# A change to a kernel

A Trainium2 kernel in raw Bass. Each change is traced through the code before it is run; then its result is given, and at the end why.

## The inputs

From the reference program:

~~~python
D_MODEL = 1024
BATCH = 1
SEQ = 512
DEPTH = 1
FOURIER_GROUPS = 4
FOURIER_WIDTH = D_MODEL // 2
FOURIER_GROUP_DIM = FOURIER_WIDTH // FOURIER_GROUPS
MLA_HEADS = 8
QK_NOPE_DIM = 64
QK_ROPE_DIM = 32
V_HEAD_DIM = (D_MODEL // 2) // MLA_HEADS
Q_LORA_RANK = 384
KV_LORA_RANK = 256
Q_BLOCK = 128
ROPE_THETA = 10000.0
D_FF = 2816
NORM_EPS = 1e-6
N_ADA = 9
W_IN_COLS = FOURIER_WIDTH + Q_LORA_RANK + KV_LORA_RANK + QK_ROPE_DIM + 2 * D_MODEL
SPLIT_1 = FOURIER_WIDTH
SPLIT_2 = SPLIT_1 + Q_LORA_RANK
SPLIT_3 = SPLIT_2 + KV_LORA_RANK
SPLIT_4 = SPLIT_3 + QK_ROPE_DIM
HEAD_DIM = 64
NSA_HEADS = 8
NSA_KV = 2
DSA_HEADS = 8
IDX_HEADS = 4
IDX_DIM = 64
CMP_LEN = 32
CMP_STRIDE = 16
CMP_HIDDEN = 2 * HEAD_DIM
SLC_LEN = 64
SLC_TOPN = 16
WIN = 512
DSA_TOPK = 256
D_FF_2 = 4 * D_MODEL
D_MIX = (NSA_HEADS + DSA_HEADS) * HEAD_DIM
EPS = 1e-6
SLC_Q_BLOCK = 16
NEG = -1e30
NSA_COLS = [NSA_HEADS * HEAD_DIM] + [NSA_KV * HEAD_DIM] * 6 + [NSA_HEADS * 3]
D_IN = sum(IN_COLS)
def setup_inputs(seed=0):
    out = dict(first_inputs(seed))
    for name, value in second_inputs(seed + 1).items():
        if name != "x":
            out[name + "_2"] = value
    return out
def setup_inputs(seed=0):
    import zlib
    import numpy as np
    out = dict(_drawn_inputs(seed))
    spreads = {}
    factors = {'ada_b': 4.127,
     'ffn1_norm': 8.0,
     'mix_norm': 8.0,
     'q_norm': 8.0,
     'w_q_up': 8.0,
     'kv_norm': 8.0,
     'w_kv_up': 4.817,
     'w_mla_out': 4.517,
     'ffn2_norm': 8.0,
     'b_ada_2': 3.469,
     'g_pre_mix_2': 4.467,
     'g_post_mix_2': 8.0,
     'g_pre_ffn_2': 8.0,
     'g_post_ffn_2': 8.0,
     'cmp_pe_k_2': 8.0,
     'cmp_pe_v_2': 56.514,
     'cmp_w1_k_2': 3.105,
     'cmp_w2_k_2': 3.165}
    for name, (base, spread) in spreads.items():
        noise = np.random.default_rng([zlib.crc32(name.encode()), seed]).standard_normal(out[name].shape)
        drawn = base * np.exp(spread * noise) if base else spread * noise
        out[name] = __import__('jax').numpy.asarray(drawn.astype(out[name].dtype))
    for name, factor in factors.items():
        out[name] = (out[name] * factor).astype(out[name].dtype)
    return out
~~~

## The kernel

This version passes the check below. Parts that the changes do not touch are left out, as marked.

~~~python
from contextlib import ExitStack
import numpy as np
import concourse.bass as bass
from concourse import mybir
F32 = mybir.dt.float32
F32R = mybir.dt.float32r
I32 = mybir.dt.int32
ALU = mybir.AluOpType
ACT = mybir.ActivationFunctionType
AX = mybir.AxisListType.X
P = 128
D = 1024
T = 512
NC = D // P
# ... lines 15 to 20 left out
NSA_HEADS, NSA_KV, HD = 8, 2, 64
IDX_HEADS = 4
CMP_LEN, CMP_STRIDE = 32, 16
N_CMP = (T - CMP_LEN) // CMP_STRIDE + 1
TOPK = min(256, T // 4)
NEG = -1e30
TAKEN = -3e38
# ... lines 28 to 35 left out
I2 = dict(qn=0, kc=512, vc=640, ks=768, vs=896, kw=1024, vw=1152, gl=1280, qd=1304, kd=1816, vd=1880,
# ... lines 37 to 51 left out
W_CMP = W_IN2 + 11
W_OUT2 = W_CMP + 4
# ... lines 54 to 65 left out
def constants():
# ... lines 67 to 76 left out
    k[:, K_CAUSAL:K_CAUSAL + T] = np.where(np.arange(T)[None, :] <= p + T - P, 0, NEG)
    for qc in range(NQ):
        n = np.arange(32)[None, :]
        seen = (n * CMP_STRIDE + CMP_LEN - 1 <= qc * P + p) & (n < N_CMP)
        k[:, K_CADD + 32 * qc:K_CADD + 32 * qc + 32] = np.where(seen, 0, NEG)
# ... lines 82 to 92 left out
def build(nc, a, out, debug=None):
# ... lines 94 to 96 left out
    def place(name, shape, dt=F32, at=None):
        n = 4 * int(np.prod(shape[1:]))
        if at is None:
            at = used[0]
            used[0] += -(-n // 32) * 32
        return nc.alloc_sbuf_tensor_at(name, shape, dt, offset=at)
    def sem(name):
        return ctx.enter_context(nc.semaphore(name))
# ... lines 105 to 108 left out
    h_hi = place("h_hi", [P, NC, T], F32R)
    h_lo = place("h_lo", [P, NC, T], F32R)
# ... lines 111 to 121 left out
    tt = place("tt", [P, 2, T])
# ... lines 123 to 126 left out
    def at(kb):
        assert arena + kb * KB <= end, kb
        return int(arena + kb * KB)
# ... lines 130 to 159 left out
    qn = place("qn", [P, 4, T], at=at(0))
    ks = place("ks", [P, 2, T], at=at(8))
    kw = place("kw", [P, 2, T], at=at(12))
    qd = place("qd", [P, 4, T], at=at(16))
    kd = place("kd", [P, T], at=at(24))
    v2 = place("v2", [P, NQ, 320], at=at(26))
    score = place("score", [P, 1152], at=at(31))
# ... lines 167 to 174 stand in the diff
    vcmp = place("vcmp", [P, 2, 64], at=at(63))
    w2sb = place("w2sb", [P, 3, 64], at=at(63.5))
# ... lines 177 to 182 stand in the diff
    kc = place("kc", [P, T + CMP_STRIDE], at=at(76))
    vc = place("vc", [P, T + CMP_STRIDE], at=at(78.25))
    qi = place("qi", [P, 2, T], at=at(80.5))
    ki = place("ki", [P, T], at=at(84.5))
    relu = place("relu", [P, 2, T], at=at(86.5))
    small2 = place("small2", [P, 64], at=at(90.5))
    y2 = place("y2", [P, NC, T], at=at(64))
# ... lines 190 to 194 left out
    ps = ctx.enter_context(nc.psum_tensor("ps", [P, 8, 512], F32))
    B_ADA, B_NORM, B_NORM2 = 4, 5, 6
    raw_in = [sem("raw_in0"), sem("raw_in1")]
    hi_done = sem("hi_done")
    split_done = sem("split_done")
    tile_used = sem("tile_used")
    x_in, kst_in, vec_in, pos_in, w2_in = sem("x_in"), sem("kst_in"), sem("vec_in"), sem("pos_in"), sem("w2_in")
    set_up = sem("set_up")
    x_tr, vec_tr, vec_ready, c_ready = sem("x_tr"), sem("vec_tr"), sem("vec_ready"), sem("c_ready")
    ada_in = [sem("ada_in0"), sem("ada_in1")]
    ada_summed, ada_mm, mod_read, fac_ready = sem("ada_summed"), sem("ada_mm"), sem("mod_read"), sem("fac_ready")
    dve_step, act_step, pool_step = sem("dve_step"), sem("act_step"), sem("pool_step")
    x_ready, y_ready = sem("x_ready"), sem("y_ready")
    n_sq, n_acc, n_sum, n_std, n_rb = (sem(f"norm_{s}") for s in ("sq", "acc", "sum", "std", "rb"))
    l_sq, l_acc, l_sum, l_std, l_rb = (sem(f"lat_{s}") for s in ("sq", "acc", "sum", "std", "rb"))
    h_t, h_hi_done, h_lo_done = sem("h_t"), sem("h_hi_done"), sem("h_lo_done")
    l_t, l_hi_done, l_lo_done = sem("l_t"), sem("l_hi_done"), sem("l_lo_done")
    ffn = [{s: sem(f"ffn{i}_{s}") for s in ("gu", "silu", "hid", "down")} for i in (1, 2)]
    f3 = {s: sem(f"ffn3_{s}") for s in ("up", "relu", "sq", "hid", "down")}
    win_mm, win_hi, win_free = sem("win_mm"), sem("win_hi"), sem("win_free")
    ang, tab_ready, sin_done = sem("ang"), sem("tab_ready"), sem("sin_done")
    rp_mm, rp_raw, rp_rot, rp_out = sem("rp_mm"), sem("rp_raw"), sem("rp_rot"), sem("rp_out")
    kv_mm, kv_ev, kr_copied = sem("kv_mm"), sem("kv_ev"), sem("kr_copied")
    at_s, at_nm, at_exp, at_p, at_tr, at_ev, at_pv = (sem(f"at_{s}") for s in ("s", "nm", "exp", "p", "tr", "ev", "pv"))
    o_hi_done, o_lo_done = sem("o_hi_done"), sem("o_lo_done")
    gate_mm, gate_done, yb_mm, yb_read, yb_sum, yb_hi, yb_lo = (
        sem(s) for s in ("gate_mm", "gate_done", "yb_mm", "yb_read", "yb_sum", "yb_hi", "yb_lo"))
    wo_mm = sem("wo_mm")
# ... lines 223 to 228 stand in the diff
    wo2_mm = sem("wo2_mm")
    ident = kst[:, K_ID:K_ID + P]
    block = ctx.enter_context(nc.Block())
    def w2d(w):
        return w.rearrange("o (k p) m -> p (o k) m", p=P)
    def tile_plan():
        t = {}
# ... lines 236 to 260 left out
        t[W_IN2 + 1] = parts(("kd", HD), ("kd", HD), ("ki", HD), ("ki", HD))
# ... lines 262 to 266 left out
        for j, name in enumerate(("ks", "kw")):
            t[W_IN2 + 7 + j] = parts(*(((name, HD * g), HD) for g in (0, 0, 1, 1)))
        t[W_IN2 + 9] = whole(w_in2[:, :, I2["qd"]:I2["qd"] + 256])
        t[W_IN2 + 10] = whole(w_in2[:, :, I2["qd"] + 256:I2["qd"] + 512])
        for j, name in enumerate(("cmp_w1_k_2", "cmp_w1_v_2")):
            src = a[name].rearrange("o (l d) j -> d (o l) j", d=HD)
            for u in range(2):
                part = src[:, 16 * u:16 * u + 16, :]
                t[W_CMP + 2 * j + u] = [(part, 0, P, 0), (part, 0, P, HD)], 16, P
# ... lines 276 to 293 left out
    def signal(ins, s, i, per, tiles=1):
        ins.then_inc(tile_used, tiles) if i % per == per - 1 else ins.then_inc(s, 1)
    def wait_product(eng, s, i, per, n0, tiles=1, before=0):
        if i % per == per - 1:
            eng.wait_ge(tile_used, n0 + (i // per + 1) * tiles)
# ... lines 299 to 302 left out
    def wait_rot2(eng, i):
        if ROT2[i][1]:
            eng.wait_ge(tile_used, ROT2[i][0] + 1)
        else:
            eng.wait_ge(rp_mm, 6 + sum(1 - last for _, last in ROT2[:i + 1]))
    @block.sync
    def _(sp):
# ... lines 310 to 334 left out
        for i in range(2):
# ... lines 336 to 365 left out
            else:
                for n in range(W_IN2, W_FFN3):
                    load_tile(n)
                    if n == W_CMP:
# ... lines 370 to 389 left out
    def _(pool):
        def split(n, kc, cols, i=0, per=0, first=False, rows=P):
            size = kc * cols
            src, hi, lo = (t[0:rows, n % 2, 0:size] for t in (raw, w_hi, w_lo))
            pool.wait_ge(raw_in[n % 2], i * (8 * per) + arrived[n])
            if not first:
                pool.wait_ge(tile_used, i * per + (n - 1))
            pool.tensor_tensor(hi[:, 0:8], src[:, 0:8], ones[:, 0:8], ALU.mult)
            hi_rest, src_rest = hi[:, 8:size], src[:, 8:size]
            pool.tensor_scalar(hi_rest, src_rest, 1.0, 1.0, ALU.mult, ALU.mult).then_inc(hi_done, 1)
            pool.wait_ge(hi_done, i * per + (n + 1))
            pool.tensor_tensor(lo, src, hi.bitcast(F32), ALU.subtract).then_inc(split_done, 1)
# ... lines 402 to 428 left out
    def half_of(t, h, c=None):
        r = HD * (h % 2)
        return t[r:r + HD] if c is None else t[r:r + HD, c]
    def causal_mask(qc):
        return kst[:, K_CAUSAL + T - P * (qc + 1):K_CAUSAL + T]
    SCORE_AT = [None, 0, 256, 640]
    def dsa_mask(qc):
        return causal_mask(0) if qc == 0 else score[:, SCORE_AT[qc]:SCORE_AT[qc] + P * (qc + 1)]
    def block2_units():
        units = []
        for h in range(NSA_HEADS):
            g = h // (NSA_HEADS // NSA_KV)
            for b, k in enumerate((ks, kw)):
                units.append(dict(
                    q=(lambda h, qc: half_of(qn, h, h // 2)[:, P * qc:P * qc + P]),
                    k=(lambda h, n, k=k, g=g: half_of(k, h, g)[:, 0:n]), h=h,
                    width=lambda qc: P * (qc + 1), mask=causal_mask, scale=HD ** -0.5,
                    gate=(lambda qc, h=h, b=b: gsig[:, qc, 3 * h + 1 + b:3 * h + 2 + b]),
                    v=(lambda h, c, b=b, g=g: v2[:, c, P * b + HD * g:P * b + HD * g + HD]), causal=True,
                    first=b == 0, last=b == 1, cmp=g if b == 0 else None))
        for h in range(8):
            units.append(dict(
                q=(lambda h, qc: half_of(qd, h, h // 2)[:, P * qc:P * qc + P]),
                k=(lambda h, n: half_of(kd, h)[:, 0:n]), h=h,
                width=lambda qc: P * (qc + 1), mask=dsa_mask, scale=HD ** -0.5, gate=None,
                v=(lambda h, c: v2[:, c, 256:320]), causal=True, first=True, last=True, cmp=None))
        return units
    ATT = [dict(units=mla_units(), t0=0, u0=0, c0=0, pt=pt1, p=p1, small=small1),
# ... lines 457 to 461 left out
    def _(pe):
        def mm3(o, wh, wl, xh, xl, start, stop):
            pe.matmul(o, wh, xh, start=start, stop=False)
            pe.matmul(o, wh, xl, start=False, stop=False)
            return pe.matmul(o, wl, xh, start=False, stop=stop)
        def group(o, n, kc, cols, c0, m, xh, xl, k0=0, start=True, stop=True):
            wh, wl = slot(w_hi, n, kc, cols), slot(w_lo, n, kc, cols)
            for k in range(kc):
                last = mm3(o, wh[:, k, c0:c0 + m], wl[:, k, c0:c0 + m], xh[:, k0 + k], xl[:, k0 + k],
# ... lines 471 to 502 left out
        def run_ffn(i):
# ... lines 504 to 506 left out
            for half, (n0, it0, iters) in enumerate(halves):
# ... lines 508 to 512 left out
                with pe.Fori(0, iters) as it:
                    for u in range(2):
# ... lines 515 to 520 left out
                        last.then_inc(tile_used, 1)
# ... lines 522 to 527 left out
                with pe.Fori(0, 2) as jj:
                    for jo in range(2):
                        pe.wait_ge(x_ready, jj * 4 + (x0 + 2 * jo - 2))
                        for u in range(2):
# ... lines 532 to 536 left out
                            last.then_inc(tile_used, 1)
# ... lines 538 to 548 left out
        for j, outs in enumerate((((0, P), (P, P)), ((0, P), (P, P)), ((0, P), (64, QK)), ((0, P), (P, P)), ((0, P), (P, P)))):
            n = W_MIX + j
            pe.wait_ge(split_done, n + 1)
            for c0, m in outs:
                last = win_group(g, n, NC, plan[n][2], c0, m, h_hi, h_lo)
# ... lines 554 to 561 left out
        for gr in range(4):
            for sp2 in range(2):
                pe.wait_ge(win_free, g - 3)
                if sp2 == 0:
                    pe.wait_ge(win_free, 7 + gr)
                for c in range(2):
                    s = slice(P * (2 * sp2 + c), P * (2 * sp2 + c) + P)
                    last = mm3(ps[:, g % 4, 256 * c:256 * c + 256], u_hi[:, gr, s], u_lo[:, gr, s], ch, cl, True, True)
# ... lines 570 to 572 left out
        for gr in range(4):
            pe.wait_ge(win_free, max(g - 3, 18))
            for j in range(2):
                th, tl = slot(w_hi, W_DFT_S + j, 4, T), slot(w_lo, W_DFT_S + j, 4, T)
                for c in range(NQ):
                    lo = (a_lo_0, a_lo_1)[c // 2][:, c % 2, gr, P * j:P * j + P]
                    last = mm3(ps[:, g % 4], a_hi[:, c, gr, P * j:P * j + P], lo, th[:, c], tl[:, c],
                               j == 0 and c == 0, j == 1 and c == NQ - 1)
            signal(last, win_mm, gr, 4, tiles=2)
# ... lines 582 to 591 left out
        def rot(r, lhs, rows, src):
            pe.wait_ge(rp_raw, r + 1)
            if r >= 2:
                pe.wait_ge(rp_out, r - 1)
            pe.matmul(ps[0:rows, 2 + r % 2], lhs, src[0:rows, r % 2], start=True, stop=True).then_inc(rp_rot, 1)
# ... lines 597 to 615 left out
        for c in range(NQ):
            i = MLA_HEADS + c
            pe.wait_ge(kv_ev, i - 2)
            for k in range(2):
                s = slice(P * c, P * c + P)
                last = mm3(ps[:, 5 + i % 3], ln_hi[:, 3 + k, s], ln_lo[:, 3 + k, s],
                           vh[:, k, :, NOPE:P], vl[:, k, :, NOPE:P], k == 0, k == 1)
            signal(last, kv_mm, i, MLA_HEADS + NQ)
        def attention(att):
            units, t0, u0, pt = att["units"], att["t0"], att["u0"], att["pt"]
# ... lines 626 to 634 left out
            def transposes(t):
# ... lines 636 to 639 left out
                for c in range(x["width"](qc) // P):
                    last = pe.transpose(ps[:, B_T[t % 2], P * c:P * c + P],
                                        att["p"][:, t % 3, P * c:P * c + P], ident)
                last.then_inc(at_tr, 1)
            def values(u):
                x = units[u]
                h = x["h"]
                r = HD * (h % 2)
                pair = pairs_done(units, u - 1) if u else 0
                o = ps[r:r + HD, B_O[pair % 2]]
                pe.wait_ge(at_ev, t0 + 4 * u + 4)
                if x["first"] and h % 2 == 0 and pair >= 2:
                    pe.wait_ge(o_lo_done, att["c0"] + pair - 1)
# ... lines 653 to 670 left out
        pe.wait_ge(rp_out, 9)
        pe.wait_ge(kv_ev, MLA_HEADS + NQ)
        pe.wait_ge(kr_copied, 8)
        attention(ATT[0])
        for i in range(16):
# ... lines 676 to 680 left out
            last = group(ps[:, i % 4], n, NC, 256, P * (i % 2), P, h_hi, h_lo)
# ... lines 682 to 690 left out
        for i in range(8):
# ... lines 692 to 695 left out
            signal(group(ps[:, i % 4], n, NC, 256, P * (i % 2), P, h_hi, h_lo), wo_mm, i, 2)
# ... lines 697 to 708 left out
        def proj(n, half):
            i = 9 + r[0]
            pe.wait_ge(rp_raw, i - 1)
            signal(group(ps[:, i % 2], n, NC, 256, P * half, P, h_hi, h_lo), rp_mm, half, 2)
# ... lines 713 to 727 left out
        for c in range(NQ):
            s = slice(P * c, P * c + P)
            for j, (cols, c0) in enumerate(((256, 0), (92, 256))):
# ... lines 731 to 733 left out
                for k in range(NC):
                    last = mm3(ps[:, 6 + c % 2, c0:c0 + cols], h_hi[:, k, s], h_lo[:, k, s], th[:, k], tl[:, k],
                               k == 0, k == NC - 1)
            signal(last, nat_mm, c, NQ, tiles=2)
        pe.wait_ge(rp_out, 9 + 4)
# ... lines 739 to 754 left out
        pe.wait_ge(ix_relu, 11)
        group(ps[:, 6], n, NC, 256, P, P, h_hi, h_lo).then_inc(tile_used, 1)
        for j in range(4):
            next_tile(W_IN2 + 7 + j)
            for c in range(2):
                proj(W_IN2 + 7 + j, c)
        flush()
# ... lines 762 to 782 stand in the diff
                             start=True, stop=True)
        last.then_inc(cm_kv, 1)
        pe.wait_ge(cm_kv_ev, 1)
        pe.wait_ge(rp_out, 9 + 17)
        for qc in range(NQ):
            if qc >= 2:
                pe.wait_ge(cm_sub, qc - 1)
            for h in range(NSA_HEADS):
                gr = h // 4
                last = pe.matmul(ps[:, 5 - qc % 2 + 2 * (h % 2), 32 * (h // 2):32 * (h // 2) + 32],
                                 half_of(qn, h, h // 2)[:, P * qc:P * qc + P],
                                 half_of(kcmp, h)[:, 32 * gr:32 * gr + 32], start=True, stop=True)
            last.then_inc(cm_s, 1)
        for qc in range(NQ):
# ... lines 797 to 799 left out
            for gr in range(2):
                last = pe.transpose(ps[:, 3 * (qc % 2), P * gr:P * gr + P], cs[:, qc % 2, P * gr:P * gr + P], ident)
            last.then_inc(cm_tr, 1)
        pe.wait_ge(cm_ev, NQ)
        attention(ATT[1])
        pe.wait_ge(o_lo_done, 12)
        for i in range(8):
# ... lines 807 to 811 left out
            signal(group(ps[:, i % 4], n, NC, 256, P * (i % 2), P, h_hi, h_lo), wo2_mm, i, 2)
# ... lines 813 to 815 left out
        for half in range(2):
# ... lines 817 to 819 left out
            with pe.Fori(0, 4) as it:
                for u in range(2):
                    pe.wait_ge(split_done, it * 2 + (n0 + u + 1))
                    pe.wait_ge(f3["relu"], it * 4 + (16 * half - 2 + 2 * u + START))
                    for m in range(2):
                        last = group(ps[:, 2 * u + m], n0 + u, NC, 256, P * m, P, h_hi, h_lo)
                        if m == 0:
                            last.then_inc(f3["up"], 1)
                    last.then_inc(tile_used, 1)
            pe.wait_ge(f3["hid"], 16 * half + 16 + START)
            n1 = n0 + 8
            with pe.Fori(0, 2) as jj:
                for jo in range(2):
                    pe.wait_ge(y_ready, jj * 4 + (8 * half + 8 + 2 * jo - 2))
                    for u in range(2):
# ... lines 835 to 839 left out
                        last.then_inc(tile_used, 1)
        norm_sum(7)
        for m in range(NC):
# ... lines 843 to 845 left out
            for c in range(NQ):
                last = pe.transpose(ps[:, m % 4, P * c:P * c + P], xT[:, m, P * c:P * c + P], ident)
# ... lines 848 to 859 left out
    def mod_high(act, i, shift):
        for m in range(NC):
            act.wait_ge(h_t, 8 * i + m + 1)
            act.activation(h_hi[:, m], tt[:, m % 2], ACT.Identity, bias=mod[:, shift + m:shift + m + 1]).then_inc(h_hi_done, 1)
    @block.scalar
    def _(act):
        def step(ins):
            steps[0] += 1
            ins.then_inc(act_step, 1)
            act.wait_ge(act_step, steps[0])
        steps = [0]
        def rows(v, lo, n, r, c=0):
# ... lines 872 to 875 left out
        for name, n, r in (("ffn1_norm", 8, V_FFN1), ("mix_norm", 8, V_MIX), ("ffn2_norm", 8, V_FFN2),
                           ("final_norm", 8, V_FINAL), ("q_norm", 3, V_QN), ("kv_norm", 2, V_KVN), ("ada_b", 72, V_ADA1)):
            rows(a[name], 0, n, r)
        for name, n, r in (("b_ada_2", 48, V_ADA2), ("g_pre_mix_2", 8, V_PREMIX), ("g_post_mix_2", 8, V_POSTMIX),
                           ("g_pre_ffn_2", 8, V_PREFFN), ("g_post_ffn_2", 8, V_POSTFFN)):
            rows(a[name], 0, n, r - P, 1)
        for j, name in enumerate(("cmp_pe_k_2", "cmp_pe_v_2")):
            for u in range(2):
                act.dma_start(pe_nat[:, j, HD * u:HD * u + HD], a[name].rearrange("o l d -> (o l) d")).then_inc(vec_in, 16)
# ... lines 885 to 890 left out
        def run_ffn(i):
            f = ffn[i]
            for half, (n0, it0, iters) in enumerate(ffn_tiles(i)[0]):
                with act.Fori(0, iters) as it:
                    for m in range(2):
                        act.wait_ge(f["gu"], it * 2 + (2 * it0 + 1)) if m == 0 else act.wait_ge(tile_used, it * 2 + (n0 + 1))
# ... lines 897 to 906 left out
        for j in range(4):
            wait_product(act, win_mm, 6 + j, 2, W_MIX)
            act.copy(u_hi[:, j], ps[:, (6 + j) % 4]).then_inc(win_hi, 1)
# ... lines 910 to 913 left out
        for j in range(5):
            act.wait_ge(l_t, j + 1)
            act.copy(ln_hi[:, j], tt[:, j % 2]).then_inc(l_hi_done, 1)
        for j in range(8):
            g = 10 + j
            wait_product(act, win_mm, j, 8, W_DFT_D, before=5)
            act.copy(a_hi[:, 2 * (j % 2):2 * (j % 2) + 2, j // 2, :],
                     ps[:, g % 4].rearrange("p (c m) -> p c m", c=2)).then_inc(win_hi, 1)
        for j in range(4):
            g = 18 + j
            wait_product(act, win_mm, j, 4, W_DFT_S, tiles=2, before=12)
            act.copy(u_hi[:, j], ps[:, g % 4]).then_inc(win_hi, 1)
        def sines(tab, src):
            b = src
            act.wait_ge(ang, 2 * b + 1)
            act.activation(tab[:, 0], tt[:, 0], ACT.Sin, scale=0.5).then_inc(sin_done, 1)
            act.wait_ge(ang, 2 * b + 2)
            act.activation(tab[:, 1], tt[:, 1], ACT.Sin, scale=-0.5, bias=eps[:, 1:2]).then_inc(sin_done, 1)
        act.wait_ge(l_t, 5)
        act.dma_start(pos1[:], a["positions"].broadcast_to([P, T])).then_inc(pos_in, 16)
        sines(tab1, 0)
        for r in range(9):
            if r >= 2:
                act.wait_ge(rp_out, r - 1)
            if r == 0:
                act.wait_ge(win_free, 30)
                act.copy(rp_raw1[0:QK, 0], kr_raw[:]).then_inc(rp_raw, 1)
            else:
                wait_product(act, rp_mm, r - 1, 4, W_QUP)
                act.copy(rp_raw1[0:QK, r % 2], ps[0:QK, r % 2]).then_inc(rp_raw, 1)
        for i in range(MLA_HEADS + NQ):
            wait_product(act, kv_mm, i, MLA_HEADS + NQ, W_KVUP)
            if i < MLA_HEADS:
                act.copy(k_all[0:NOPE, i], ps[0:NOPE, 5 + i % 3]).then_inc(kv_ev, 1)
            else:
                act.copy(v_all[:, i - MLA_HEADS], ps[:, 5 + i % 3]).then_inc(kv_ev, 1)
        def attention(att, oh, first_chunk):
            units, t0, u0, pt, p, small = (att[k] for k in ("units", "t0", "u0", "pt", "p", "small"))
            np_ = pt.shape[1]
            steps = 4 * len(units)
            def exps(t):
                x, qc = units[t // 4], t % 4
                w = x["width"](qc)
                act.wait_ge(at_nm, t0 + t + 1)
                if t >= 3:
                    act.wait_ge(at_tr, t0 + t - 2)
                src = ps[:, B_S[t % 3], 0:w] if x["mask"] is None else p[:, t % 3, 0:w]
                act.activation(p[:, t % 3, 0:w], src, ACT.Exp, bias=small[:, 8 + t % 8:9 + t % 8], scale=x["scale"],
                               accum_out=small[:, 16 + t % 8:17 + t % 8]).then_inc(at_exp, 1)
            def turn(t):
                x, qc = units[t // 4], t % 4
                u = t // 4
                n = x["width"](qc) // P
                act.wait_ge(at_tr, t0 + t + 1)
                if u >= np_:
                    act.wait_ge(at_pv, u0 + u - np_ + 1)
                act.copy(pt[:, u % np_, 0:n, P * qc:P * qc + P],
                         ps[:, B_T[t % 2], 0:P * n].rearrange("p (c q) -> p c q", q=P)).then_inc(at_ev, 1)
            def out_high(u):
                x = units[u]
                if x["last"] and x["h"] % 2:
                    act.wait_ge(at_pv, u0 + u + 1)
                    pair = pairs_done(units, u) - 1
                    act.copy(oh[:, pair], ps[:, B_O[pair % 2]]).then_inc(o_hi_done, 1)
            for t in range(steps + 4):
                if t < steps:
                    exps(t)
                if 2 <= t < steps + 2:
                    turn(t - 2)
                if t >= 7 and (t - 3) % 4 == 0:
                    out_high((t - 7) // 4)
        act.wait_ge(l_lo_done, 5)
        attention(ATT[0], o_hi, 0)
# ... lines 987 to 989 left out
        for i in range(8):
            act.wait_ge(yb_sum, i + 1)
            act.copy(h_hi[:, i], tt[:, i % 2]).then_inc(yb_hi, 1)
# ... lines 993 to 1000 left out
        act.dma_start(pos2[:], a["positions_2"].broadcast_to([P, T])).then_inc(pos_in, 16)
        sines(tab2, 1)
        def raw_copy(i):
            wait_rot2(act, i)
            act.wait_ge(rp_out, 9 + i - 1)
            act.copy(rp_raw2[:, (9 + i) % 2], ps[:, (9 + i) % 2]).then_inc(rp_raw, 1)
# ... lines 1007 to 1013 left out
            if j >= 2:
                act.wait_ge(ix_acc, j - 1)
            w = P * (2 + j // 4)
            act.activation(relu[:, j % 2, 0:w], ps[:, 6 + j % 2, 0:w], ACT.Relu).then_inc(ix_relu, 1)
        for i in range(4, 9):
            raw_copy(i)
        act.wait_ge(tile_used, W_IN2 + 7)
# ... lines 1021 to 1040 stand in the diff
        for qc in range(NQ):
            act.wait_ge(cm_tr, qc + 1)
            act.copy(ptc[:, :, P * qc:P * qc + P],
                     ps[:, 3 * (qc % 2), 0:2 * P].rearrange("p (g q) -> p g q", g=2)).then_inc(cm_ev, 1)
        attention(ATT[1], h_hi, 0)
        norm_squares(act, 5, y_ready, 0, y2)
        norm_root(act, 5)
# ... lines 1048 to 1050 left out
        for half in range(2):
            n0 = W_FFN3 + 16 * half
            with act.Fori(0, 4) as it:
                for j in range(4):
                    u, m = j // 2, j % 2
                    act.wait_ge(f3["up"], it * 2 + (8 * half + u + 1)) if m == 0 else act.wait_ge(tile_used, it * 2 + (n0 + u + 1))
# ... lines 1057 to 1061 left out
    def _(dve):
        count = [0]
        def step(ins):
            count[0] = count[0] + 1
            ins.then_inc(dve_step, 1)
            dve.wait_ge(dve_step, count[0])
# ... lines 1068 to 1094 left out
        def modulated(i, factor, shift):
            for m in range(NC + 1):
                if m < NC:
                    if m >= 2:
                        dve.wait_ge(h_lo_done, 8 * i + m - 1)
                    dve.scalar_tensor_tensor(tt[:, m % 2], xT[:, m], column(fac, factor + m), rb[:],
                                             ALU.mult, ALU.mult).then_inc(h_t, 1)
                if m >= 1:
# ... lines 1103 to 1105 left out
                    dve.scalar_tensor_tensor(h_lo[:, k], tt[:, k % 2], column(mod, shift + k), h_hi[:, k].bitcast(F32),
                                             ALU.add, ALU.subtract).then_inc(h_lo_done, 1)
        def ada_step(s, i=0, per=0):
# ... lines 1109 to 1113 left out
            step(dve.tensor_scalar(ada_sum[:, b], ada[:, b, 0], cT[:, c, 0:1], None, ALU.mult))
            for j in range(1, NC):
                ins = dve.scalar_tensor_tensor(ada_sum[:, b], ada[:, b, j], cT[:, c, j:j + 1], ada_sum[:, b],
                                               ALU.mult, ALU.add)
# ... lines 1118 to 1138 left out
        def gained(dst, scale_at, gain):
            step(dve.scalar_tensor_tensor(fac[:, dst:dst + 8], mod[:, scale_at:scale_at + 8], 1.0, vec[:, gain:gain + 8],
                                          ALU.add, ALU.mult))
# ... lines 1142 to 1144 left out
        def add_product(bank, m, factor):
            dve.scalar_tensor_tensor(xT[:, m], ps[:, bank], column(fac, factor + m), xT[:, m],
                                     ALU.mult, ALU.add).then_inc(x_ready, 1)
        def run_ffn(i):
            f = ffn[i]
            for half, (n0, it0, iters) in enumerate(ffn_tiles(i)[0]):
# ... lines 1151 to 1153 left out
                with dve.Fori(0, iters) as it:
# ... lines 1155 to 1157 left out
                    for m in range(2):
                        dve.wait_ge(f["silu"], it * 2 + (2 * it0 + m + 1 + START))
                        dve.wait_ge(f["gu"], it * 2 + (2 * it0 + 2)) if m == 0 else dve.wait_ge(tile_used, it * 2 + (n0 + 2))
                        k = 2 * it + m
                        dve.wait_ge(f["hid"], it * 2 + (2 * it0 + m + START))
                        step(dve.tensor_tensor(tt[:, m], sg[:, m], ps[:, 2 + m], ALU.mult))
                        step(dve.tensor_copy(g_hi[:, bass.ds(k, 1)], tt[:, m:m + 1]))
                        dve.tensor_tensor(g_lo[:, bass.ds(k, 1)], tt[:, m:m + 1], g_hi[:, bass.ds(k, 1)].bitcast(F32),
                                          ALU.subtract).then_inc(f["hid"], 1)
                count[0] = start + per * iters
                if i == 0 and half == 0:
                    read_mod(16, 40, V_ADA1 + 16, ADA_START + 12)
                    step(dve.tensor_scalar(fac[:, A_G1:A_G1 + 8], mod[:, 16:24], 0.5, None, ALU.mult))
                x0 = ((X_F1A, X_F1B), (X_F2A, X_F2B))[i][half]
                n1 = n0 + 2 * iters
                def down(m):
# ... lines 1174 to 1176 left out
                    dve.wait_ge(tile_used, n1 + 2 * (m // 2) + 2)
# ... lines 1178 to 1188 left out
        step(dve.tensor_scalar(fac[:, A_G3:A_G3 + 8], mod[:, 64:72], 0.5, None, ALU.mult))
# ... lines 1190 to 1205 left out
        for j in range(4):
            dve.wait_ge(win_hi, j + 1)
            dve.tensor_tensor(u_lo[:, j], ps[:, (6 + j) % 4], u_hi[:, j].bitcast(F32), ALU.subtract).then_inc(win_free, 1)
# ... lines 1209 to 1212 left out
        for j in range(6):
            if j < 5:
                if j >= 2:
                    dve.wait_ge(l_lo_done, j - 1)
                dve.scalar_tensor_tensor(tt[:, j % 2], lat[:, j], column(vec, V_QN + j), (std if j < 3 else rb)[:],
                                         ALU.mult, ALU.mult).then_inc(l_t, 1)
            if j >= 1:
# ... lines 1220 to 1222 left out
                dve.tensor_tensor(ln_lo[:, k], tt[:, k % 2], ln_hi[:, k].bitcast(F32), ALU.subtract).then_inc(l_lo_done, 1)
        for j in range(8):
            g = 10 + j
            dve.wait_ge(win_hi, 4 + j + 1)
            sp2, gr = j % 2, j // 2
            dve.tensor_tensor((a_lo_0, a_lo_1)[sp2][:, :, gr, :], ps[:, g % 4].rearrange("p (c m) -> p c m", c=2),
                              a_hi[:, 2 * sp2:2 * sp2 + 2, gr, :].bitcast(F32), ALU.subtract).then_inc(win_free, 1)
        for j in range(4):
            dve.wait_ge(win_hi, 12 + j + 1)
            dve.tensor_tensor(u_lo[:, j], ps[:, (18 + j) % 4], u_hi[:, j].bitcast(F32), ALU.subtract).then_inc(win_free, 1)
# ... lines 1233 to 1235 left out
        def angles(b, pos, tab):
            freq = column(kst, K_FREQ + b)
            dve.wait_ge(pos_in, 16 * (b + 1))
            step(dve.tensor_copy(tt[:, 0], pos))
            step(dve.tensor_scalar(tt[:, 0], tt[:, 0], freq, None, ALU.mult))
            magic = 1.5 * 2.0 ** 23
            step(dve.tensor_scalar(tt[:, 1], tt[:, 0], float(1 / (2 * np.pi)), magic, ALU.mult, ALU.add))
            step(dve.tensor_scalar(tt[:, 1], tt[:, 1], -magic, None, ALU.add))
# ... lines 1244 to 1246 left out
            for c in (c1, c2, c3):
                step(dve.scalar_tensor_tensor(tt[:, 0], tt[:, 1], -c, tt[:, 0], ALU.mult, ALU.add))
            dve.tensor_scalar(tt[:, 0], tt[:, 0], 1.0, None, ALU.mult).then_inc(ang, 1)
            dve.wait_ge(ang, 2 * b + 1)
            dve.scalar_tensor_tensor(tt[:, 1], tt[:, 0], -1.0, tt[:, 0], ALU.mult, ALU.max).then_inc(ang, 1)
            dve.wait_ge(sin_done, 2 * b + 2)
            step(dve.scalar_tensor_tensor(tt[:, 0], tab[:, 0], 2.0, tab[:, 1], ALU.mult, ALU.mult))
            step(dve.scalar_tensor_tensor(tt[:, 1], tab[:, 0], -2.0, tab[:, 0], ALU.mult, ALU.mult))
            step(dve.tensor_scalar(tab[:, 0], tt[:, 1], 1.0, None, ALU.add))
            step(dve.tensor_copy(tab[:, 1], tt[:, 0]))
        angles(0, pos1[:], tab1)
        def rotate(r, rows, src, tab, dst):
            dve.wait_ge(rp_raw, r + 1)
            dve.wait_ge(rp_out, r)
            step(dve.tensor_tensor(tt[0:rows, 0], src[0:rows, r % 2], tab[0:rows, 0], ALU.mult))
            dve.wait_ge(rp_rot, r + 1)
            step(dve.tensor_tensor(tt[0:rows, 1], ps[0:rows, 2 + r % 2], tab[0:rows, 1], ALU.mult))
            dve.tensor_tensor(dst, tt[0:rows, 0], tt[0:rows, 1], ALU.add).then_inc(rp_out, 1)
        rotate(0, QK, rp_raw1, tab1, kr_raw[:])
        dve.wait_ge(rp_out, 1)
        for h in range(MLA_HEADS):
# ... lines 1268 to 1282 stand in the diff
                x, qc = units[t // 4], t % 4
                w = x["width"](qc)
                dve.wait_ge(at_s, t0 + t + 1)
                s = ps[:, B_S[t % 3], 0:w]
                mx = small[:, t % 8:t % 8 + 1]
                if x["mask"] is None:
                    step(dve.tensor_reduce(mx, s, AX, ALU.max))
                else:
                    if t >= 3:
                        dve.wait_ge(at_tr, t0 + t - 2)
                    step(dve.tensor_tensor_reduce(out=p[:, t % 3, 0:w], in0=s, in1=x["mask"](qc), scale=1.0, scalar=-3e38,
                                                  op0=ALU.add, op1=ALU.max, accum_out=mx))
                dve.tensor_scalar(small[:, 8 + t % 8:9 + t % 8], mx, -x["scale"], None, ALU.mult).then_inc(at_nm, 1)
            def normalised(t):
                x, qc = units[t // 4], t % 4
                w = x["width"](qc)
                dve.wait_ge(at_exp, t0 + t + 1)
                rs = small[:, 24 + t % 8:25 + t % 8]
                step(dve.reciprocal(rs, small[:, 16 + t % 8:17 + t % 8]))
                pr = p[:, t % 3, 0:w]
                if x["gate"] is None:
                    dve.tensor_scalar(pr, pr, rs, None, ALU.mult).then_inc(at_p, 1)
                else:
                    dve.tensor_scalar(pr, pr, rs, x["gate"](qc), ALU.mult, ALU.mult).then_inc(at_p, 1)
            def out_low(u):
                x = units[u]
                if x["last"] and x["h"] % 2:
                    pair = pairs_done(units, u) - 1
# ... lines 1311 to 1317 stand in the diff
                if 1 <= t < steps + 1:
# ... lines 1319 to 1327 stand in the diff
        for m in range(NC):
            dve.wait_ge(gate_done, m + 1)
            step(dve.tensor_tensor(ya[:, m], ya[:, m], gate[:, m], ALU.mult))
        for m in range(NC + 1):
            if m < NC:
                wait_product(dve, yb_mm, m, 4, W_MLA)
                dve.wait_ge(gate_done, 16)
                dve.tensor_tensor(gate[:, m], ps[:, m % 4], gate[:, 8 + m], ALU.mult).then_inc(yb_read, 1)
# ... lines 1336 to 1338 left out
                dve.tensor_tensor(tt[:, m % 2], gate[:, m], ya[:, m], ALU.add).then_inc(yb_sum, 1)
            if m >= 1:
# ... lines 1341 to 1343 left out
                dve.tensor_tensor(h_lo[:, k], tt[:, k % 2], h_hi[:, k].bitcast(F32), ALU.subtract).then_inc(yb_lo, 1)
        def mix_out(m):
            wait_product(dve, wo_mm, m, 2, W_OUT)
            dve.scalar_tensor_tensor(xT[:, m], ps[:, m % 4], column(mod, 40 + m), xT[:, m],
                                     ALU.mult, ALU.add).then_inc(x_ready, 1)
# ... lines 1349 to 1355 left out
        for dst, g, v in ((A_POSTMIX, 72 + 16, V_POSTMIX), (A_POSTFFN, 72 + 40, V_POSTFFN)):
            step(dve.tensor_tensor(fac[:, dst:dst + 8], mod[:, g:g + 8], vec[:, v:v + 8], ALU.mult))
        norm_inverse(3)
        def final_norm(m):
            dve.scalar_tensor_tensor(xT[:, m], xT[:, m], column(vec, V_FINAL + m), rb[:],
                                     ALU.mult, ALU.mult).then_inc(x_ready, 1)
        chunks_then_add(4, final_norm)
        norm_inverse(4)
        modulated(3, A_PREMIX, 72)
        dve.wait_ge(h_lo_done, 32)
        angles(1, pos2[:], tab2)
        for t in (kc, vc):
# ... lines 1368 to 1373 stand in the diff
        rotate2(1, qi[:, 1])
        rotate2(2, kd[:])
        rotate2(3, ki[:])
        for c in range(NQ):
            dve.wait_ge(nat_sig, c + 1)
            b = 6 + c % 2
            step(dve.tensor_copy(v2[:, c, 0:256], ps[:, b, 0:256]))
            step(dve.tensor_copy(v2[:, c, 256:320], ps[:, b, 280:344]))
            dve.tensor_scalar(wsc[:, c, :], ps[:, b, 344:348], IDX_HEADS ** -0.5 * 64 ** -0.5, None, ALU.mult).then_inc(nat_ev, 1)
        dve.wait_ge(nat_ev, NQ)
        for j in range(12):
            qc, h = 1 + j // 4, j % 4
            w = P * (qc + 1)
            s = score[:, SCORE_AT[qc]:SCORE_AT[qc] + w]
            dve.wait_ge(ix_relu, j + 1)
            if h == 0:
                dve.tensor_scalar(s, relu[:, j % 2, 0:w], wsc[:, qc, 0:1], None, ALU.mult).then_inc(ix_acc, 1)
            else:
                dve.wait_ge(ix_acc, j)
                dve.scalar_tensor_tensor(s, relu[:, j % 2, 0:w], wsc[:, qc, h:h + 1], s, ALU.mult, ALU.add).then_inc(ix_acc, 1)
# ... lines 1394 to 1404 stand in the diff
                dve.wait_ge(vc_ev, 1)
            dve.wait_ge(rp_out, 9 + 9)
            v = src[:].rearrange("p (a b) -> p b a", b=CMP_STRIDE)
            for c in range(2):
                pe_col = vec[:, V_PE + 32 * j + 16 * c:V_PE + 32 * j + 16 * c + 16].unsqueeze(2).broadcast_to([P, 16, 32])
                dve.tensor_tensor(tt[:, c].rearrange("p (l n) -> p l n", n=32), v[:, :, c:c + 32], pe_col,
                                  ALU.add).then_inc(blk_t, 1)
# ... lines 1412 to 1430 stand in the diff
        def per_head(col, qc):
            return c8[:, col, :].unsqueeze(2).broadcast_to([P, 8, 32])
        def mask8(first, qc):
            return kst[:, first + 32 * qc:first + 32 * qc + 32].unsqueeze(1).broadcast_to([P, 8, 32])
        def heads(t):
            return t.rearrange("p (h n) -> p h n", n=32)
        def cmp_scores(qc):
# ... lines 1438 to 1441 left out
            for odd in range(2):
                mask = kst[:, K_CADD + 32 * qc:K_CADD + 32 * qc + 32].unsqueeze(1).broadcast_to([P, 4, 32])
                ins = dve.tensor_tensor(s[:, odd:8:2], heads(ps[:, 5 - qc % 2 + 2 * odd, 0:128]), mask, ALU.add)
            step(ins)
            step(dve.tensor_reduce(c8[:, 0, :], s, AX, ALU.max))
            dve.tensor_tensor(s, s, per_head(0, qc), ALU.subtract).then_inc(cm_sub, 1)
        def cmp_probs(qc):
            s = heads(cs[:, qc % 2])
            dve.wait_ge(cm_exp, qc + 1)
            step(dve.tensor_reduce(c8[:, 1, :], s, AX, ALU.add))
            step(dve.reciprocal(c8[:, 1, :], c8[:, 1, :]))
            g = gsig[:, qc, :].rearrange("p (h b) -> p h b", b=3)[:, :, 0]
            step(dve.tensor_tensor(c8[:, 2, :], c8[:, 1, :], g, ALU.mult))
            step(dve.tensor_tensor(s, s, mask8(K_CMUL, qc), ALU.mult))
            dve.tensor_tensor(s, s, per_head(2, qc), ALU.mult).then_inc(cm_p, 1)
        for qc in range(NQ + 1):
            if qc < NQ:
                cmp_scores(qc)
# ... lines 1460 to 1466 stand in the diff
        def add_normed(factor, first):
            def chunk(m):
                if m:
                    dve.wait_ge(x_ready, first + m)
                step(dve.scalar_tensor_tensor(tt[:, m % 2], y2[:, m], column(fac, factor + m), rb[:], ALU.mult, ALU.mult))
                dve.tensor_tensor(xT[:, m], xT[:, m], tt[:, m % 2], ALU.add).then_inc(x_ready, 1)
            return chunk
# ... lines 1474 to 1479 left out
        for half in range(2):
            n0 = W_FFN3 + 16 * half
            start = count[0]
            with dve.Fori(0, 4) as it:
                count[0] = it * 4 + start
                for j in range(4):
# ... lines 1486 to 1488 left out
                    dve.tensor_tensor(tt[:, j % 2], sg3[:, j], sg3[:, j], ALU.mult).then_inc(f3["sq"], 1)
                    dve.wait_ge(f3["sq"], it * 4 + (16 * half + j + 1 + START))
                    step(dve.tensor_copy(g_hi[:, bass.ds(k, 1)], tt[:, j % 2:j % 2 + 1]))
                    dve.tensor_tensor(g_lo[:, bass.ds(k, 1)], tt[:, j % 2:j % 2 + 1], g_hi[:, bass.ds(k, 1)].bitcast(F32),
                                      ALU.subtract).then_inc(f3["hid"], 1)
            count[0] = start + 16
            n1 = n0 + 8
            def down(m):
                dve.wait_ge(tile_used, n1 + 2 * (m // 2) + 2)
# ... lines 1498 to 1533 left out
~~~

## The check

Each version is built for the chip and then run in the instruction-level simulator with its race detector on. The run must end, and the outputs must be finite and agree with the reference within bounds. A version can fail by a data race, a semaphore race, a deadlock, NaN or inf, wrong values, a read of memory that it has not written, or a refusal by the build. The simulator fills memory that was never written with NaN and refuses most reads of bytes that still belong to an earlier tile. The race detector takes semaphore waits and drains, with what follows from them, as order. Queue order serves between TensorE's matmuls and transposes, except in the row-tile case below; on another engine it does not order a compute instruction's write after an earlier compute instruction's read, whatever the distance. It also counts as data races, when nothing orders them, two engines on one PSUM bank and 32-partition quadrant, reads included; two matmuls from different row tiles of one tiling mode into one bank and quadrant; and two Pool instructions in which different Q7 cores both read or both write the same 16 partitions, the cores being counted from each operand's start partition. A wait on an engine's compute instruction covers its earlier compute instructions. Most reads of SBUF or PSUM bytes last written under another tensor's name are refused, padding included.

## Change 1, to the kernel above

~~~diff
--- before.py
+++ after.py
@@ -167,8 +167,8 @@
     ptc = place("ptc", [P, NSA_KV, T], at=at(36))
     p2 = place("p2", [P, 3, T], at=at(40))
     pt2 = place("pt2", [P, 2, NQ, T], at=at(46))
-    blk_hi = place("blk_hi", [P, 2, 32, 32], F32R, at=at(46))
-    blk_lo = place("blk_lo", [P, 2, 32, 32], F32R, at=at(54))
+    blk_hi = place("blk_hi", [P, CMP_LEN, NSA_KV, 32], F32R, at=at(46))
+    blk_lo = place("blk_lo", [P, CMP_LEN, NSA_KV, 32], F32R, at=at(54))
     gsig = place("gsig", [P, NQ, 24], at=at(62))
     wsc = place("wsc", [P, NQ, 4], at=at(62.5))
     kcmp = place("kcmp", [P, 64], at=at(62.75))
@@ -177,6 +177,7 @@
     hid_k = place("hid_k", [P, 2, 32], at=at(64.25))
     hid_v = place("hid_v", [P, 2, 4, 32], at=at(64.5))
     cs = place("cs", [P, 2, 256], at=at(65.5))
+    hid_nat = place("hid_nat", [HD, 2, P], at=at(65.5))
     c8 = place("c8", [P, 4, 8], at=at(67.5))
     tab2 = place("tab2", [P, 2, T], at=at(68))
     rp_raw2 = place("rp_raw2", [P, 2, T], at=at(72))
@@ -223,6 +224,7 @@
     nat_mm, nat_sig, nat_ev = sem("nat_mm"), sem("nat_sig"), sem("nat_ev")
     ix_mm, ix_relu, ix_acc, score_ready = sem("ix_mm"), sem("ix_relu"), sem("ix_acc"), sem("score_ready")
     vc_ev, blk_t, blk_hi_done, blk_lo_done = sem("vc_ev"), sem("blk_t"), sem("blk_hi_done"), sem("blk_lo_done")
+    cm_hid, cm_hid_ev, blk_clear = sem("cm_hid"), sem("cm_hid_ev"), sem("blk_clear")
     cm_gelu, cm_kv, cm_kv_ev = sem("cm_gelu"), sem("cm_kv"), sem("cm_kv_ev")
     cm_s, cm_sub, cm_exp, cm_p, cm_tr, cm_ev = (sem(f"cmp_{s}") for s in ("s", "sub", "exp", "p", "tr", "ev"))
     out_tr, out_ev, out_done = sem("out_tr"), sem("out_ev"), sem("out_done")
@@ -762,21 +764,20 @@
         for j in range(2):
             pe.wait_ge(blk_lo_done, j + 1)
             pe.wait_ge(vc_ev, 1)
-            if j:
-                pe.wait_ge(cm_gelu, 1)
             for u in range(2):
                 n = W_CMP + 2 * j + u
                 next_tile(n)
                 wh, wl = slot(w_hi, n, 16, P), slot(w_lo, n, 16, P)
-                for gr in range(2):
-                    rows = slice(HD * gr, HD * gr + HD)
-                    for l in range(16):
-                        last = mm3(ps[:, (5, 7)[gr], 0:32], wh[rows, l], wl[rows, l],
-                                   blk_hi[rows, j, 16 * u + l], blk_lo[rows, j, 16 * u + l],
-                                   u == 0 and l == 0, u == 1 and l == 15)
+                for l in range(16):
+                    bh, bl = (t[:, 16 * u + l].rearrange("p g n -> p (g n)") for t in (blk_hi, blk_lo))
+                    last = mm3(ps[0:2 * 32, (5, 7)[j], 0:P], bh, bl, wh[:, l], wl[:, l],
+                               u == 0 and l == 0, u == 1 and l == 15)
                 last.then_inc(tile_used, 1)
+        for j in range(2):
+            pe.wait_ge(cm_gelu, j + 1)
+            pe.transpose(ps[:, 6, HD * j:HD * j + HD], hid_nat[:, j], ident[0:HD, 0:HD]).then_inc(cm_hid, 1)
         pe.wait_ge(w2_in, 48)
-        pe.wait_ge(cm_gelu, 2)
+        pe.wait_ge(cm_hid_ev, 2)
         pe.matmul(ps[:, 6, 0:64], w2sb[:, 0:2, :], hid_k[:, :, :], start=True, stop=True)
         for gr in range(2):
             last = pe.matmul(ps[:, 6, 64 + 64 * gr:128 + 64 * gr], hid_v[:, gr, :, :], w2sb[:, 2, :],
@@ -1021,20 +1022,19 @@
         act.copy(vc[:, 0:T], ps[:, 6]).then_inc(vc_ev, 1)
         for i in range(9, 17):
             raw_copy(i)
-            if i in (12, 14):
-                j = (i - 12) // 2
+            if i in (12, 16):
+                j = (i - 12) // 4
+                act.wait_ge(blk_clear, 2)
                 act.wait_ge(blk_t, 2 * j + 2)
-                act.copy(blk_hi[:, j].rearrange("p l n -> p (l n)"), tt[:].rearrange("p a b -> p (a b)")).then_inc(blk_hi_done, 1)
+                if j:
+                    act.wait_ge(tile_used, W_CMP + 2)
+                for gr in range(2):
+                    rows = slice(HD * gr, HD * gr + HD)
+                    last = act.copy(blk_hi[rows, :, gr, :], tt[rows].rearrange("p a (l n) -> p (a l) n", n=32))
+                last.then_inc(blk_hi_done, 1)
         for j in range(2):
             act.wait_ge(tile_used, W_CMP + 2 * j + 2)
-            if j == 0:
-                for gr in range(2):
-                    last = act.activation(hid_k[:, gr, 0:N_CMP], ps[:, (5, 7)[gr], 0:N_CMP], ACT.Gelu_apprx_tanh)
-            else:
-                for gr in range(2):
-                    for rep in range(4):
-                        last = act.activation(hid_v[:, gr, rep, 0:N_CMP], ps[:, (5, 7)[gr], 0:N_CMP], ACT.Gelu_apprx_tanh)
-            last.then_inc(cm_gelu, 1)
+            act.activation(hid_nat[:, j], ps[0:HD, (5, 7)[j], 0:P], ACT.Gelu_apprx_tanh).then_inc(cm_gelu, 1)
         for qc in range(NQ):
             act.wait_ge(cm_sub, qc + 1)
             act.activation(cs[:, qc % 2], cs[:, qc % 2], ACT.Exp, scale=HD ** -0.5).then_inc(cm_exp, 1)
@@ -1268,15 +1268,7 @@
             dve.tensor_copy(k_all[NOPE:QK, h], kr_raw[NOPE:QK]).then_inc(kr_copied, 1)
         for h in range(MLA_HEADS):
             rotate(1 + h, QK, rp_raw1, tab1, q_all[:, h])
-        ROUNDS = TOPK // 8
-        def select_round(i):
-            qc, r = 1 + i // ROUNDS, i % ROUNDS
-            s = score[:, SCORE_AT[qc]:SCORE_AT[qc] + P * (qc + 1)]
-            step(dve.max(c8[:, 3, :], s))
-            step(dve.match_replace(out=s, in_to_replace=c8[:, 3, :], in_values=s, imm_value=TAKEN))
-            if r == ROUNDS - 1:
-                step(dve.tensor_scalar(s, s, TAKEN / 2, NEG, ALU.is_gt, ALU.mult))
-        def attention(att, oh, ol, selects=0):
+        def attention(att, oh, ol, between=None):
             units, t0, u0, pt, p, small = (att[k] for k in ("units", "t0", "u0", "pt", "p", "small"))
             steps = 4 * len(units)
             def maxima(t):
@@ -1311,7 +1303,6 @@
                     dve.wait_ge(o_hi_done, att["c0"] + pair + 1)
                     dve.tensor_tensor(ol[:, pair], ps[:, B_O[pair % 2]], oh[:, pair].bitcast(F32),
                                       ALU.subtract).then_inc(o_lo_done, 1)
-            done = 0
             for t in range(steps + 5):
                 if t < steps:
                     maxima(t)
@@ -1319,9 +1310,8 @@
                     normalised(t - 1)
                 if t >= 8 and (t - 4) % 4 == 0:
                     out_low((t - 8) // 4)
-                if done < selects:
-                    select_round(done)
-                    done += 1
+                if between and t % 3 == 2:
+                    between(1)
         dve.wait_ge(rp_out, 9)
         dve.wait_ge(l_hi_done, 5)
         attention(ATT[0], o_hi, o_lo)
@@ -1368,6 +1358,9 @@
             step(dve.memset(t[:, T:T + CMP_STRIDE], 0.0))
         step(dve.memset(hid_k[:], 0.0))
         step(dve.memset(hid_v[:], 0.0))
+        for t in (blk_hi, blk_lo):
+            dve.memset(t[:].bitcast(F32), 0.0).then_inc(blk_clear, 1)
+        dve.wait_ge(blk_clear, 2)
         def rotate2(i, dst):
             rotate(9 + i, P, rp_raw2, tab2, dst)
         rotate2(0, qi[:, 0])
@@ -1394,11 +1387,27 @@
             if h == 3:
                 dve.wait_ge(ix_acc, j + 1)
                 step(dve.tensor_tensor(s, s, causal_mask(qc), ALU.add))
+        ROUNDS = TOPK // 8
+        def select_round(i):
+            qc, r = 1 + i // ROUNDS, i % ROUNDS
+            s = score[:, SCORE_AT[qc]:SCORE_AT[qc] + P * (qc + 1)]
+            step(dve.max(c8[:, 3, :], s))
+            step(dve.match_replace(out=s, in_to_replace=c8[:, 3, :], in_values=s, imm_value=TAKEN))
+            if r == ROUNDS - 1:
+                step(dve.tensor_scalar(s, s, TAKEN / 2, NEG, ALU.is_gt, ALU.mult))
+        selected = [0]
+        def select(rounds):
+            for _ in range(min(rounds, 3 * ROUNDS - selected[0])):
+                select_round(selected[0])
+                selected[0] += 1
         for i in range(4):
             rotate2(4 + i, qn[:, i])
+            select(2)
         rotate2(8, kc[:, 0:T])
+        select(2)
         for i, (t, c) in enumerate(((ks, 0), (ks, 1), (kw, 0), (kw, 1))):
             rotate2(9 + i, t[:, c])
+            select(2)
         def blocks(j):
             src = (kc, vc)[j]
             if j:
@@ -1412,19 +1421,27 @@
         def blocks_low(j):
             dve.wait_ge(blk_t, 2 * j + 2)
             dve.wait_ge(blk_hi_done, j + 1)
-            dve.tensor_tensor(blk_lo[:, j].rearrange("p l n -> p (l n)"), tt[:].rearrange("p a b -> p (a b)"),
-                              blk_hi[:, j].rearrange("p l n -> p (l n)").bitcast(F32), ALU.subtract).then_inc(blk_lo_done, 1)
+            for gr in range(2):
+                rows = slice(HD * gr, HD * gr + HD)
+                last = dve.tensor_tensor(blk_lo[rows, :, gr, :], tt[rows].rearrange("p a (l n) -> p (a l) n", n=32),
+                                         blk_hi[rows, :, gr, :].bitcast(F32), ALU.subtract)
+            last.then_inc(blk_lo_done, 1)
             dve.wait_ge(blk_lo_done, j + 1)
         dve.wait_ge(rp_out, 9 + 13)
         blocks(0)
         blocks_low(0)
-        rotate2(13, qd[:, 0])
-        rotate2(14, qd[:, 1])
-        dve.wait_ge(rp_out, 9 + 15)
+        for i in range(4):
+            rotate2(13 + i, qd[:, i])
+            select(2)
+        dve.wait_ge(rp_out, 9 + 17)
         blocks(1)
+        select(4)
         blocks_low(1)
-        rotate2(15, qd[:, 2])
-        rotate2(16, qd[:, 3])
+        dve.wait_ge(cm_hid, 1)
+        dve.tensor_copy(hid_k[:, :, 0:N_CMP], ps[:, 6, 0:HD].rearrange("p (g n) -> p g n", n=32)[:, :, 0:N_CMP]).then_inc(cm_hid_ev, 1)
+        dve.wait_ge(cm_hid, 2)
+        dve.tensor_copy(hid_v[:, :, :, 0:N_CMP], ps[:, 6, HD:2 * HD].rearrange("p (g n) -> p g n", n=32)[:, :, 0:N_CMP]
+                        .unsqueeze(2).broadcast_to([P, NSA_KV, 4, N_CMP])).then_inc(cm_hid_ev, 1)
         dve.wait_ge(cm_kv, 1)
         step(dve.tensor_copy(kcmp[:], ps[:, 6, 0:64]))
         dve.tensor_copy(vcmp[:].rearrange("p g d -> p (g d)"), ps[:, 6, 64:192]).then_inc(cm_kv_ev, 1)
@@ -1460,7 +1477,7 @@
             if qc >= 1:
                 cmp_probs(qc - 1)
         dve.wait_ge(rp_out, 9 + 17)
-        attention(ATT[1], h_hi, h_lo, selects=3 * ROUNDS)
+        attention(ATT[1], h_hi, h_lo, between=select)
         def out2(m):
             wait_product(dve, wo2_mm, m, 2, W_OUT2)
             dve.tensor_copy(y2[:, m], ps[:, m % 4]).then_inc(y_ready, 1)
~~~

### Trace

1. Hunks in order.
- `blk_hi`/`blk_lo` become [128,32,2,32], still 8 KiB each at `at(46)` and `at(54)`.
- New `hid_nat` [64,2,128] at `at(65.5)`, 1 KiB, on the first half of `cs` (65.5 to 67.5).
- New semaphores `cm_hid`, `cm_hid_ev`, `blk_clear`.
- PE: the `cm_gelu` wait for j=1 is removed. The block becomes the stationary operand, output `ps[0:64,(5,7)[j],0:128]`. Two transposes go into bank 6, columns 64j to 64j+64. The last wait becomes `cm_hid_ev >= 2`.
- ACT: `blk_hi` copies at i=12 and 16, per row half, behind `blk_clear`, `blk_t`, `tile_used`. One Gelu per j writes `hid_nat[:, j]`.
- DVE: `select_round` moves, `attention` takes `between`.
- DVE: `done = 0` is removed.
- DVE: `between(1)` runs at `t % 3 == 2`.
- DVE: memsets of `blk_hi`, `blk_lo`, incrementing `blk_clear`.
- DVE: `select` calls between rotations.
- DVE: `blocks_low` per row half, rotations 13 to 16 ahead of `blocks(1)`, two copies from bank 6 into `hid_k`, `hid_v`.
- DVE: `attention(..., between=select)`.

2. Product shapes. `bh` is [128,64], indexed (g n). Rows 0-63 hold data only at g=0, rows 64-127 only at g=1, and the rest is memset zero. The plan loads `part` at rows 0 and `HD`, so `wh[:, l]` is [128,128] with the weights twice. The output [64,128] is hidden(g,n) by hidden column, the transpose of the old result. `mm3(o, bh, bl, wh, wl)` forms bh·wh + bh·wl + bl·wh. Each group has one `start`, at u=0, l=0, in its own bank. The zero halves are never overwritten, since both j write only `[rows, :, gr, :]`.

3. Reuse of the single block buffer. Does j=1 overwrite what PE still reads for j=0? ACT waits `tile_used >= W_CMP + 2`, which the last matmul of j=0, u=1 raises. DVE writes `blk_lo` after `blk_hi_done >= 2`, which follows from that wait. The memsets precede ACT's writes through `blk_clear >= 2` and DVE's through its own wait. The earlier owners of 46 to 62 KiB and of 65.5 KiB are placed in left-out lines.

4. Deadlock from the new order? PE's `flush()` issues all rotations before the j loop. ACT runs `raw_copy(12)` and then waits `blk_t >= 2`. DVE gives that after rotation 12 (`rp_out` 22) without needing a later raw copy. `raw_copy(16)` needs `rp_out >= 24`, reached by rotation 14. ACT then waits `blk_t >= 4`, given after rotation 16 and `rp_out >= 26`, and `W_CMP + 2`, which needs `blk_lo_done >= 1`. No cycle forms. `tt` is rewritten by rotation 13 only after `blk_lo_done >= 1`, which covers ACT's read through `blk_hi_done`.

5. Selection count. `TOPK` = min(256,128) = 128, `ROUNDS` = 16, total 48. Before attention: 8 + 2 + 8 + 8 + 4 = 30. The remaining 18 come at t = 2, 5, ..., 53. The first DSA unit is 16, so t=64, and `dsa_mask(1)` is first read at t=65. All rounds are finished, each closed by `step`. `c8[:, 3]` is apart from `c8[:, 0:3]`. `select(4)` between `blocks(1)` and `blocks_low(1)` does not touch `tt`.

6. Banks 5 and 7. The Gelu for j=0 reads bank 5 after `W_CMP + 2` while PE writes bank 7 for j=1, so dropping the `cm_gelu` wait is safe. Bank 7 was read earlier by ACT's relu and DVE's `v2` copies. PE's `ix_relu >= 11` and `vc_ev >= 1` follow ACT's reads, and `blk_lo_done` follows DVE's. The score matmuls into banks 5, 4, 7, 6 come after `cm_gelu >= 2` and `cm_kv_ev >= 1`.

7. `hid_nat` against `cs`. DVE first writes `cs[:, 0]` in `cmp_scores`, after `cm_kv >= 1`. That increment comes from a matmul later than both transposes, so their reads of `hid_nat` are covered. Each half of `hid_nat` is written by its Gelu before `cm_gelu >= j + 1` lets PE read it.

8. Bank 6, the new traffic. The lines are:
- PE j=0: `wait_ge(cm_gelu, 1)`, transpose to `ps[:, 6, 0:64]`, `cm_hid` becomes 1.
- PE j=1: `wait_ge(cm_gelu, 2)`, transpose to `ps[:, 6, 64:128]`, `cm_hid` becomes 2.
- DVE: `wait_ge(cm_hid, 1)`, `tensor_copy(hid_k..., ps[:, 6, 0:HD]...)`, `cm_hid_ev` becomes 1.
- DVE: `wait_ge(cm_hid, 2)`, copy from `ps[:, 6, 64:128]`, `cm_hid_ev` becomes 2.

Is the first copy ordered against the second transpose? The copy waits only for `cm_hid >= 1`, so it need not follow transpose 1. Transpose 1 waits only for `cm_gelu >= 2`. That comes from ACT's second Gelu, which follows `tile_used >= W_CMP + 4`, and that follows `blk_lo_done >= 2`. On DVE, `blocks_low(1)` stands before the copy, so this chain says nothing about the copy. PE's `wait_ge(cm_hid_ev, 2)` stands after both transposes. Neither access precedes the other.

9. Do the disjoint columns save it? Both accesses span all 128 partitions of bank 6, so all four quadrants. The Trainium skill, PSUM — Partial Sum Buffer, states that two engines on one bank and quadrant collide even at different addresses, and that guards must go by bank and quadrant. The check counts such a pair as a data race. The missing order is in the wait structure, so it holds on every schedule. Timing also brings the two close: PE reaches transpose 0 only after the j=1 matmuls, DVE is already waiting at `cm_hid >= 1`, and the second Gelu is released by those same matmuls. This is a TensorE write against a VectorE read on bank 6.

10. Remaining bank 6 accesses. Transpose 0 follows ACT's `vc` copy through `vc_ev >= 1`. The matmuls into `ps[:, 6, 0:192]` follow both copies through `cm_hid_ev >= 2`. The copies write columns 0:31 of each 32, and column 31 keeps the memset zero.

11. Legality. The transposes read fp32 [64,128] from SBUF with `ident[0:64, 0:64]` and write fp32 [128,64] to PSUM, both at partition 0. In `blocks_low` both SBUF inputs start at the same partition, 0 or 64. ACT and DVE may read PSUM. The stationary `bh` is contiguous after `p (g n)`. The memset writes the F32R tensors through an F32 view, and the Trainium skill does not say whether the builder objects. Three semaphores are added, and the full count is not formed here.

12. Weighing. Shapes, selection counts, `blk` reuse and `hid_nat` close on quoted waits, and no cycle appears. One fault is certain from the printed lines: the copy into `hid_k` reading bank 6 is unordered against the second transpose writing bank 6. A build refusal would come earlier, but no printed line establishes one. The forecast is a data race by PSUM bank conflict.

Verdict before the run: it fails with a data race (chance of passing: 6 in 100).

### Result

The version failed with a data race.

~~~text
PsumBankConflict: PSUM bank conflict (core 0): PE WRITE(ps) and the earlier DVE READ(ps) both use PSUM bank 6, partitions 0-31, and nothing orders them: the earlier instruction is DVE instruction #1229 and engine PE is only synchronized with DVE instructions through #1228.
Prior Instruction I-10858 : DVE TensorCopy wait:S[cm_hid]>=1 out=[dt.float32@hid_k_114_set:[[64, 128], [32, 2], [1, 31]]] in=[dt.float32@ps_set+3072:[[4096, 128], [32, 2], [1, 31]]]  update:S[cm_hid_ev]++1
Current Instruction I-5379 :  PE Matmult wait:S[cm_gelu]>=2 out=[dt.float32@ps_set+3136:[[4096, 128], [1, 64]]] in=[dt.float32@kst_55_set:[[1122, 64], [1, 64]], dt.float32@hid_nat_117_set+128:[[256, 64], [1, 128]]] start_tensor_calc=True stop_tensor_calc=True is_transpose=True tile_size=(64, 128) tile_position=(0, 0)  update:S[cm_hid]++1
~~~

## Trying a fix

Step 8 found this. DVE #1229 is the `hid_k` copy behind `cm_hid` >= 1; the PE write at ps+3136 is transpose j=1 behind `cm_gelu` >= 2, both in bank 6. A repair can order the pair; waiting for both transposes before either copy takes one line.

~~~diff
--- before.py
+++ after.py
@@ -1438,5 +1438,5 @@
         select(4)
         blocks_low(1)
-        dve.wait_ge(cm_hid, 1)
+        dve.wait_ge(cm_hid, 2)
         dve.tensor_copy(hid_k[:, :, 0:N_CMP], ps[:, 6, 0:HD].rearrange("p (g n) -> p g n", n=32)[:, :, 0:N_CMP]).then_inc(cm_hid_ev, 1)
         dve.wait_ge(cm_hid, 2)
~~~

With `cm_hid` >= 2 both DVE copies follow both bank 6 writes, and the next PE writes there still wait for `cm_hid_ev` >= 2. No cycle arises: the second transpose needs `cm_gelu` >= 2, whose chain from DVE ends at `blk_lo_done` >= 2, raised earlier in DVE order. The remaining risk is a fault later in the run, such as wrong values or an overlap with a tile in a left-out line, which the first stop hid. Chance of passing: 88 in 100.

The patched version passed the check.

The pass confirms that the missing order between the first copy and the second transpose was the fault; the patched version was not run on a chip. The patch cures it. It gives up the chance for the `hid_k` copy to run before the second transpose, and makes the later `dve.wait_ge(cm_hid, 2)` redundant. A wait for `cm_hid_ev >= 1` on PE before the j=1 transpose would order the pair the other way round.

## Why change 1 failed

The rule comes from the Trainium skill, PSUM — Partial Sum Buffer: two engines must not touch one bank and quadrant at once, even at different addresses. Before the change the Gelu read banks 5 and 7 directly, and this part of the kernel put no transposes into bank 6; DVE read the key and value products there only after `cm_kv`. A chip is at risk whenever the copy and the transpose overlap in time: that page reports a collision error, and mostly wrong data for the reader.

The trace in hindsight. Step 8 found the unordered pair, and step 9 decided it with the bank and quadrant rule; both hold. So do the counts of step 5. Step 3 left the earlier owners of the reused bytes to left-out lines, step 4 relied on the left-out `flush()`, and step 11 left the F32-view memset and the semaphore count open. The run reached simulation, so the build accepts both. The patched version keeps the lines of steps 3 and 4, so the checker accepts them; that settles nothing about the chip.

To carry over. When a change packs two TensorE outputs into different columns of one PSUM bank and quadrant and another engine reads the first after its own semaphore, check that the second write waits for that read, that the read waits for both writes, or that the second output goes to another bank or quadrant. The same holds for any two engines on one bank and quadrant, reads included.
